# A change to a kernel

A Trainium2 kernel in Tile. Each change is traced through the code before it is run; then its result is given, and at the end why.

## The inputs

From the reference program:

~~~python
D_MODEL = 1024
BATCH = 1
SEQ = 256
DEPTH = 2
GRID_W = 64
CTX_LEN = 256
RWKV_WIDTH = D_MODEL // 2
RWKV_HEAD = 64
RWKV_HEADS = RWKV_WIDTH // RWKV_HEAD
DECAY_LORA = 64
ICLR_LORA = 64
GATE_LORA = 128
CONV_WIDTH = D_MODEL - RWKV_WIDTH
CONV_K = 3
LNX_EPS = 64e-5
DIFF_HEADS = 4
DIFF_HEAD = 64
DIFF_VHEAD = 2 * DIFF_HEAD
DIFF_WIDTH = DIFF_HEADS * DIFF_VHEAD
NA_HEADS = 8
NA_HEAD = 64
NA_WIDTH = NA_HEADS * NA_HEAD
NA_MAX_ROWS = 8
NA_COLS = 16
ROPE_BASE = 10000.0
Q_BLOCK = 128
SUBLN_EPS = 1e-5
N_GROUPS = 4
EXPERTS_PER_GROUP = 4
N_EXPERTS = N_GROUPS * EXPERTS_PER_GROUP
TOP_K_IN_GROUP = 2
D_EXPERT = 512
RMS_EPS = 1e-6
N_EVEN = (DEPTH + 1) // 2
N_ODD = DEPTH // 2
EVEN_WIDTHS = (RWKV_WIDTH, RWKV_WIDTH, RWKV_WIDTH, DECAY_LORA, DECAY_LORA, ICLR_LORA, ICLR_LORA, GATE_LORA, CONV_WIDTH, CONV_WIDTH, CONV_WIDTH)
EVEN_PROJ = sum(EVEN_WIDTHS)
ODD_PROJ = sum(ODD_WIDTHS)
kernel_name = 'hybrid_rwkv7_shortconv_diffattn_natten_hmoe'
F32 = jnp.float32
~~~

The reference program's inputs, by name, type and shape:

~~~text
x: float32 [1, 256, 1024]
c: float32 [1, 1024]
ctx: float32 [1, 256, 1024]
c_ctx: float32 [1024]
ada_w: float32 [2, 1024, 6144]
ada_b: float32 [2, 6144]
norm_g: float32 [2, 2, 1024]
final_g: float32 [1024]
ev_w_in: float32 [1, 1024, 3456]
ev_w_out: float32 [1, 1024, 1024]
ev_decay_w0: float32 [1, 2, 512]
ev_decay_up: float32 [1, 2, 64, 512]
ev_iclr_a0: float32 [1, 2, 512]
ev_iclr_up: float32 [1, 2, 64, 512]
ev_gate_up: float32 [1, 128, 512]
ev_k_k: float32 [1, 512]
ev_k_a: float32 [1, 512]
ev_r_k: float32 [1, 8, 64]
ev_lnx_w: float32 [1, 512]
ev_lnx_b: float32 [1, 512]
ev_conv_w: float32 [1, 3, 512]
od_w_in: float32 [1, 1024, 3072]
od_w_out: float32 [1, 1024, 1024]
od_lambda: float32 [1, 4, 64]
od_subln: float32 [1, 128]
od_rel_bias: float32 [1, 8, 15, 31]
moe_wg: float32 [2, 1024, 4]
moe_bg: float32 [2, 4]
moe_we: float32 [2, 1024, 16]
moe_be: float32 [2, 16]
moe_w1: float32 [2, 16, 1024, 512]
moe_w3: float32 [2, 16, 1024, 512]
moe_w2: float32 [2, 16, 512, 1024]
~~~

## The kernel

This version passes the check below. Parts that the changes do not touch are left out, as marked.

~~~python
import itertools
import math
from contextlib import ExitStack, contextmanager
import numpy as np
import concourse.bass as bass
import concourse.tile as tile
from concourse import mybir
from concourse._compat import with_exitstack
F32 = mybir.dt.float32
F32R = mybir.dt.float32r
BF16 = mybir.dt.bfloat16
I32 = mybir.dt.int32
# ... lines 13 to 15 left out
PSUM = bass.MemoryType.PSUM
DRAM = bass.MemoryType.DRAM
P = 128
D = 1024
# ... lines 20 to 31 left out
def host_consts():
# ... lines 33 to 39 left out
    c[:, C_TRI:C_TRI + 128] = p[:, None] < j[None]
    c[:, C_ONE:C_ONE + 128] = 1.0
    c[:, C_IOTA:C_IOTA + 128] = j[None]
    m = np.arange(64)
    c[:, C_PI:C_PI + 128] = 8 * (p[:, None] % 2) + j[None] // 16 == j[None] % 16
    c[:, C_BM:C_BM + 64] = (p[:, None] % 64) // 16 == m[None] // 16
    c[:, C_SMALL:C_SMALL + 4] = [4, 3, 2, 1]
    c[:, C_SMALL + 4:C_SMALL + 20] = np.arange(16)
# ... lines 48 to 55 stand in the diff
    p = np.arange(P)
    inv = np.float32(10000.0) ** (-np.arange(16, dtype=np.float32) / np.float32(16))
    t = np.arange(L)
    pos = np.stack([t // 64, t % 64]).astype(np.float32)
    ang = pos[(p % 64) // 32] * inv[p % 16][:, None]
    c[:, 0:256] = np.cos(ang)
    c[:, 256:512] = np.where(((p % 32) < 16)[:, None], -np.sin(ang), np.sin(ang))
    c[p, 512 + (p ^ 16)] = 1.0
# ... lines 64 to 77 left out
def host_arrays(x):
    names = ["x", "ctx", "ada_w", "ada_b", "norm_g", "final_g", "ev_w_in", "ev_w_out", "ev_decay_up", "ev_iclr_up",
             "ev_gate_up", "od_w_in", "od_w_out", "od_lambda", "od_subln", "moe_w1", "moe_w3", "moe_w2"]
# ... lines 81 to 90 left out
def tile_kernel(ctx: ExitStack, tc: tile.TileContext, I, out, stage=99, dbg=None):
    nc = tc.nc
    dbg = dbg or {}
    mm, act = nc.tensor.matmul, nc.scalar.activation
    V, G = nc.vector, nc.gpsimd
# ... lines 96 to 98 left out
    cp = ctx.enter_context(tc.tile_pool(name="cp", bufs=1))
    ring0 = ctx.enter_context(tc.tile_pool(name="ring", bufs=NRING))
    slots = [(ring0, "w", NRING, None)] * NRING
    turn = [0]
    halves = {}
    def unit(shape):
# ... lines 105 to 108 left out
        if half == 0:
            halves[tag] = pool.tile([P, 2, D], F32, tag=tag, name="w", bufs=n)
        t = halves[tag][:, half, :]
        return t if len(shape) == 1 else t.rearrange("p (k f) -> p k f", k=shape[0])
    es_ps = ctx.enter_context(ExitStack())
    psums = {}
    def psum(**banks):
        es_ps.close()
        psums.clear()
        pp = es_ps.enter_context(tc.tile_pool(name="pp", bufs=1, space=PSUM))
        psums.update({t: (pp, n) for t, n in banks.items()})
    dr = ctx.enter_context(tc.tile_pool(name="dr", bufs=1, space=DRAM))
# ... lines 121 to 127 left out
    def ps(nm, tag="ps"):
        pp, n = psums.get(tag) or psums["ps"]
        return pp.tile([P, 512], F32, tag=tag if tag in psums else "ps", name=nm, bufs=n)
# ... lines 131 to 144 left out
    def split(src, hi, lo):
        for inst in (act(hi, src, AF.Copy), V.tensor_tensor(lo, src, hi.bitcast(F32), op=ALU.subtract)):
            if token[0]:
                inorder(inst, token[0])
# ... lines 149 to 162 left out
    def ada_steps(l, g):
# ... lines 164 to 166 left out
        for i in range(2):
            nc.gpsimd.dma_start(abt[i:128:32], bass.AP(tensor=I["ada_b"].tensor, offset=I["ada_b"].offset + off,
                                                       ap=[[512, 4], [1, 512]]))
        acc = ps("ada", "ad")
        for k in range(8):
            for h in range(2):
                w = unit([1024])
                c0 = g * 2048 + h * 1024
                nc.sync.dma_start(w, I["ada_w"][l, k * 128:(k + 1) * 128, c0:c0 + 1024])
# ... lines 176 to 178 left out
                if (k, h) != (7, 1):
                    yield
        sb = abt
        V.tensor_tensor(sb, acc, abt, op=ALU.add)
# ... lines 183 to 188 left out
        else:
            for i in range(2):
                nc.gpsimd.dma_start(bass.AP(tensor=adaD.tensor, offset=adaD.offset + (l * 2 + i) * 6144 + g * 2048,
                                            ap=[[512, 4], [1, 512]]), sb[i:128:32])
        yield
    def ada_group(l, g):
        for _ in ada_steps(l, g):
            pass
    def bcast(pool, tag, l, i, v, bufs=1, n=D, off=0, dst=None):
        t = pool.tile([P, n], F32, tag=tag, name=tag, bufs=bufs) if dst is None else dst
        nc.gpsimd.dma_start(t, bass.AP(tensor=adaD.tensor, offset=adaD.offset + (l * 2 + i) * 6144 + v * D + off,
                                       ap=[[0, P], [1, n]]))
        return t
    def token_tile(xs, t):
        return xs[t // 2][:, t % 2, :]
    def norm_T(l, xs, npool, hhi, hlo, tags):
        xn = [cp.tile([P, 2, D], F32, tag=tg, name="xn") for tg in ("x3", "x4")]
        st = npool.tile([P, 4], F32, tag="st", name="st")
        for t in range(4):
            act(token_tile(xn, t), token_tile(xs, t), AF.Square, accum_out=st[:, t:t + 1])
        V.tensor_scalar(st, st, 1.0 / D, 1e-6, op0=ALU.mult, op1=ALU.add)
        act(st, st, AF.Sqrt)
        V.reciprocal(st, st)
        for t in range(4):
            V.tensor_scalar(token_tile(xn, t), token_tile(xs, t), st[:, t:t + 1], None, op0=ALU.mult)
        mcol = npool.tile([P, 2, 8], F32, tag="mcol", name="mcol")
        sc = adaC[:, 2:4, :, :].rearrange("p j m i -> p i (j m)")
        sh = adaC[:, 0:2, :, :].rearrange("p j m i -> p i (j m)")
        gcol = cols[:, PC["ng"] + l * 16:PC["ng"] + l * 16 + 8]
        for i in range(2):
            V.scalar_tensor_tensor(mcol[:, i, :], sc[:, i, :], 1.0, gcol, op0=ALU.add, op1=ALU.mult)
        for k in range(8):
            tp = ps("nT")
            for t in range(4):
                nc.tensor.transpose(tp[:, t * 128:(t + 1) * 128], token_tile(xn, t)[:, k * 128:(k + 1) * 128], ident)
            hf = npool.tile([P, 512], F32, tag=tags[k % 2], name="hf")
            for i in range(2):
                s = slice(256, 512) if i == 0 else slice(0, 256)
# ... lines 227 to 240 stand in the diff
            G.tensor_tensor(sc[i], sc[i], ngb, op=ALU.mult)
            G.tensor_tensor(sc[i], sc[i], ngb, op=ALU.add)
        for t in (2, 3, 0, 1):
            i, c = 1 if t < 2 else 0, slice(t * 128, t * 128 + 128)
            n, s = token_tile(xn, t), st[:, t, 0:1]
# ... lines 246 to 252 stand in the diff
            V.reciprocal(s, s)
            for g in range(2):
                hs = slice(g * 512, g * 512 + 512)
                V.scalar_tensor_tensor(n[:, hs], n[:, hs], s, sh[i][:, hs], op0=ALU.mult, op1=ALU.add)
                tp = ps("nT")
# ... lines 258 to 280 stand in the diff
            order = [(k, a) for k in range(8) for a in range(len(tiles))]
            for k, a in order if h == 0 else sorted(order, key=lambda o: (o[1], o[0])):
                c = slice(a * 128, a * 128 + 128)
                whi, wlo = ws[k]
                mm(accs[a], ohi[:, k, c], whi, start=(k == 0), stop=False)
                mm(accs[a], ohi[:, k, c], wlo, start=False, stop=False)
                mm(accs[a], olo[:, k, c], whi, start=False, stop=(k == 7))
                if k == 7:
                    t = tiles[a]
                    tt = pool.tile([P, 512], F32, tag="wt", name="wt", bufs=2)
                    V.tensor_tensor(tt, accs[a], g1[1 if t < 2 else 0], op=ALU.mult)
                    (G if h == 0 and a % 2 else V).tensor_tensor(token_tile(x1, t)[:, hs], tt, token_tile(x1, t)[:, hs],
                                                                 op=ALU.add)
                    done(a, h)
# ... lines 295 to 297 left out
    def moe(l, tiles, cap, ng, x1, pm, pn, hhi, hlo):
        NT, Z = len(tiles), 14 * cap
        nconds = 2 if l == 0 else 1
        yD = dr.tile([Z + P, D], F32, name="yD") if l == 0 else None
        hD = dr.tile([NT * P, D], F32, name=f"hD{l}")
# ... lines 303 to 311 left out
        nc.gpsimd.dma_start(rt, I["rt"][l])
        wge = rt[:, 0:160].rearrange("p (k n) -> p k n", k=8)
        lg = pm.tile([P, NT, 20], F32, name="lg")
        st = pm.tile([P, NT, 2], F32, name="st2")
        ngb = pn.tile([P, D], F32, tag="hT", name="ngb")
        nc.gpsimd.dma_start(ngb, bass.AP(tensor=I["norm_g"].tensor,
                                         offset=I["norm_g"].offset + (2 * l + 1) * D, ap=[[0, P], [1, D]]))
        sc2 = [bcast(pn, f"sc2{i}", l, i, 4) for i in range(nconds)]
        sh2 = [bcast(pn, f"sh2{i}", l, i, 3) for i in range(nconds)]
        for i in range(nconds):
            V.scalar_tensor_tensor(sc2[i], sc2[i], 1.0, ngb, op0=ALU.add, op1=ALU.mult)
        hold = {}
        def token_norm(a, h):
            t = tiles[a]
            i = 1 if t < 2 else 0
            hs_ = slice(h * 512, h * 512 + 512)
            if h == 0 and a % 2 == 0:
                hold[a // 2] = cp.tile([P, 2, D], F32, tag=("x4", "x3")[a // 2], name="hfs")
            hf, s = hold[a // 2][:, a % 2, :], st[:, a, 0:1]
            act(hf[:, hs_], token_tile(x1, t)[:, hs_], AF.Square, accum_out=st[:, a, h:h + 1])
            V.tensor_tensor(hf[:, hs_], token_tile(x1, t)[:, hs_], sc2[i][:, hs_], op=ALU.mult)
            if h == 0:
                return
            V.tensor_tensor(s, s, st[:, a, 1:2], op=ALU.add)
            V.tensor_scalar(s, s, 1.0 / D, 1e-6, op0=ALU.mult, op1=ALU.add)
# ... lines 337 to 340 left out
            for g in range(2):
                hs_ = slice(g * 512, g * 512 + 512)
# ... lines 343 to 346 left out
            acc2 = ps("rl", "rl")
            hT2 = pn.tile([P, D], F32, tag="hT", name="hT")
            for g in range(2):
                acc = ps("rT", "rT")
# ... lines 351 to 360 left out
        def route():
# ... lines 362 to 411 left out
            def rest():
                g_, s_ = T_([NT, 4], "g_"), T_([NT], "s_")
# ... lines 414 to 426 left out
                for j, f in enumerate((f1, f2)):
                    t16 = T_([NT, 16], f"t16{j}")
                    if l == 0:
# ... lines 430 to 434 left out
                        V.tensor_scalar(ra, ra, float(cap), None, op0=ALU.is_lt)
# ... lines 436 to 446 left out
                V.tensor_scalar(over, rk0, float(cap), None, op0=ALU.is_ge)
                V.tensor_tensor(over, over, comb, op=ALU.mult)
                V.tensor_scalar(cm, cm, float(cap), 16.0, op0=ALU.is_gt, op1=ALU.mult)
                V.tensor_copy(nexp, cm)
            return rest
        def experts(pe, ysb, rest, spare=None):
            N = ng * cap
            NG = 16 // ng
            groups = {}
            def lists(g):
                Pg = pe.tile([P, NT, N] if l == 0 else [P, NT, ng, 2, cap], F32R, tag="Pg", name="Pg")
                iota = cst[:, C_IOTA:C_IOTA + cap]
                for a in range(NT):
                    if l == 1:
                        V.tensor_tensor(Pg[:, a], iota[:, None, None, :].to_broadcast([P, ng, 2, cap]),
                                        rk[:, a, g * ng:(g + 1) * ng, None, None].to_broadcast([P, ng, 2, cap]),
                                        op=ALU.is_equal)
                    elif g == 0 or a % 2:
                        V.tensor_tensor(Pg[:, a].rearrange("p (e c) -> p e c", e=ng),
                                        iota[:, None, :].to_broadcast([P, ng, cap]),
                                        rk[:, a, g * ng:(g + 1) * ng, None].to_broadcast([P, ng, cap]), op=ALU.is_equal)
                    else:
                        for e in range(ng):
                            G.tensor_scalar(Pg[:, a, e * cap:(e + 1) * cap], iota, rk[:, a, g * ng + e:g * ng + e + 1],
                                            None, op0=ALU.is_equal)
                XT = [pe.tile([P, 8, N], dt, tag=f"XT{i}", name="XT", bufs=2)
                      for i, dt in enumerate((F32R, F32R) if l == 0 else (F32,))]
                groups[g] = (Pg, XT)
            def gather(g, k):
# ... lines 476 to 481 left out
                if l == 0:
                    split(acc[:, 0:N], XT[0][:, k], XT[1][:, k])
                else:
                    act(XT[0][:, k], acc[:, 0:N], AF.Copy)
            def start0(e, es_, XT):
                hs = []
                for m in ("moe_w1", "moe_w3"):
                    acc = ps("h", "h")
# ... lines 490 to 497 stand in the diff
                            mm(acc[0:cap, :], XT[0][:, k, es_], whi[:, kk_], start=(k == 0), stop=False)
                            mm(acc[0:cap, :], XT[0][:, k, es_], wlo[:, kk_], start=False, stop=False)
                            mm(acc[0:cap, :], XT[1][:, k, es_], whi[:, kk_], start=False, stop=(k == 7))
                        if hh < 3 or m == "moe_w1":
                            yield
                gg = pe.tile([P, 512], F32, tag="gg", name="gg", bufs=l + 1)
                act(gg[0:cap], hs[0], AF.Silu)
                V.tensor_tensor(gg[0:cap], gg[0:cap], hs[1], op=ALU.mult)
                yield gg
            def finish0(e, gg):
                acc = ps("gT", "gT")
                for f in range(4):
                    nc.tensor.transpose(acc[:, f * cap:(f + 1) * cap], gg[0:cap, f * 128:(f + 1) * 128],
                                        ident[0:cap, 0:cap])
                gT = [pe.tile([P, 4, cap], F32R, tag=f"gT{i}", name="gT", bufs=2) for i in range(2)]
                split(acc[:, 0:4 * cap].rearrange("p (f c) -> p f c", f=4), *gT)
                y = [ps("y0", "y"), ps("y1", "y")]
# ... lines 515 to 528 stand in the diff
                for hh in range(4):
                    ws = [wload(I[m][l, e, hh * 256:(hh + 1) * 256, :], 2, 512) for m in ("moe_w1", "moe_w3")]
                    for kk_ in range(2):
                        k = hh * 2 + kk_
                        for j in range(2):
                            mm(acc[64 * j:64 * j + 64, :], XT[0][:, k, es_], ws[j][:, kk_, :],
                               start=(k == 0), stop=(k == 7))
                    if hh < 3:
                        yield
# ... lines 538 to 540 left out
                yield gg
            def finish1(e, gg):
                acc = ps("gT", "gT")
                for f in range(4):
                    nc.tensor.transpose(acc[:, f * cap:(f + 1) * cap], gg[64:128, f * 128:(f + 1) * 128],
                                        ident[64:128, 64:128])
                gT = pe.tile([P, 4, cap], F32, tag="gT", name="gT", bufs=2)
                act(gT, acc[:, 0:4 * cap].rearrange("p (f c) -> p f c", f=4), AF.Copy)
                y = ps("y0", "y")
                for f in range(4):
                    w = unit([1024])
                    nc.sync.dma_start(w, I["moe_w2"][l, e, f * 128:(f + 1) * 128, :])
                    for h in range(2):
                        mm(y[64 * h:64 * h + 64, :], gT[:, f, :], w[:, h * 512:(h + 1) * 512],
# ... lines 555 to 557 left out
            def beyond(room):
# ... lines 559 to 564 left out
                with tc.For_i(0, n, 1) as e:
                    V.tensor_copy(oc[:, :, None], over[:, :, bass.ds(e, 1)])
                    for a, t in enumerate(tiles):
                        nc.sync.dma_start(hb, hD[a * P:(a + 1) * P, :])
                        for k in range(8):
                            acc = ps("fT", "gT")
# ... lines 571 to 573 left out
                        for f in range(4):
                            for j, m in enumerate(("moe_w1", "moe_w3")):
                                nc.sync.dma_start(wb, I[m][l, bass.ds(e, 1), :, f * 128:(f + 1) * 128]
# ... lines 577 to 584 left out
                            acc = ps("fT", "gT")
                            nc.tensor.transpose(acc[:, 0:128], gb, ident)
                            V.tensor_copy(gTb, acc[:, 0:128])
                            nc.sync.dma_start(w2b, I["moe_w2"][l, bass.ds(e, 1), f * 128:(f + 1) * 128, :]
# ... lines 589 to 591 left out
                        for h in range(2):
                            hs_ = slice(h * 512, (h + 1) * 512)
                            V.scalar_tensor_tensor(hb[:, hs_], y[h], oc[:, a:a + 1], g2[t][:, hs_],
                                                   op0=ALU.mult, op1=ALU.mult)
                            V.tensor_tensor(token_tile(x1, t)[:, hs_], hb[:, hs_], token_tile(x1, t)[:, hs_], op=ALU.add)
            def begin(e):
                g, j = divmod(e, ng)
                return start(e, slice(j * cap, (j + 1) * cap), groups[g][1])
# ... lines 600 to 607 left out
            def add_y(t, hs_, y, tt, eng=V):
                V.tensor_tensor(tt, y, g2[t][:, hs_], op=ALU.mult)
                eng.tensor_tensor(token_tile(x1, t)[:, hs_], tt, token_tile(x1, t)[:, hs_], op=ALU.add)
            def all0():
                zt = ysb[:, 1, :]
                G.memset(zt, 0.0)
                nc.gpsimd.dma_start(yD[Z:Z + P, :], zt)
                rooms = []
                order = [(2, 2), (3, 3), (0, 0), (1, 1)]
                r = slice(0, cap)
                steps = begin(0)
                for e in range(16):
                    g, j = divmod(e, ng)
                    if j == 0 and g + 1 < NG:
                        lists(g + 1)
                    if e == 15:
# ... lines 624 to 630 stand in the diff
                                G.tensor_tensor(token_tile(x1, t), y0, token_tile(x1, t), op=ALU.add)
                    else:
                        for gg in steps:
                            pass
                        token[0] = "last" if e == 14 else None
                        steps = begin(e + 1)
                        next(steps)
                        token[0] = None
                    if e == 13:
# ... lines 640 to 642 left out
                        for i in range(2):
                            acc = ps("PT", "gT")
                            for a in range(NT):
                                one = groups[NG - 1][0][:, a, N - (2 - i) * cap:N - (1 - i) * cap].bitcast(F32)
# ... lines 647 to 653 left out
                    if e < 14:
# ... lines 655 to 657 left out
                        nc.gpsimd.dma_start(yD[e * cap:(e + 1) * cap, :], o[r, :])
                    else:
                        for h in range(2):
                            weighted(y[h], sw[r, e - 14:e - 13], yhi(e - 14, h)[r], ylo(e - 14, h)[r])
                    gather_next(e)
                    if e == 12:
                        for t in [cp.tile([P, 2, D], F32, tag="x3", name="room")] + [
                                pe.tile([P, N * 8 // D, D], F32, tag=f"XT{i}", name="room", bufs=2) for i in range(2)]:
# ... lines 666 to 675 stand in the diff
                    for h in range(2):
                        acc = ps("sc", "h")
                        for i in range(2):
                            mm(acc, PT[r, i, a], yhi(i, h)[r], start=(i == 0), stop=False)
                            mm(acc, PT[r, i, a], ylo(i, h)[r], start=False, stop=(i == 1))
                        hs_ = slice(h * 512, h * 512 + 512)
                        add_y(t, hs_, acc, ysb[:, a % 2, hs_])
            def all1():
                accs = [[ps("ac", "acc") for _ in range(2)] for _ in range(2)]
                def places(g):
                    PT = pe.tile([P, ng, NT, 128], F32R, tag="PT", name="PT", bufs=2)
                    sw = pe.tile([P, ng], F32, tag="sw", name="sw", bufs=2)
                    for j in range(ng):
                        acc = ps("PT", "gT")
                        ones_ = [groups[g][0][:, a, j].rearrange("p i c -> p (i c)").bitcast(F32) for a in range(NT)]
                        for a, one in enumerate(ones_):
                            nc.tensor.transpose(acc[:, a * 128:(a + 1) * 128], one, ident)
                        for a, one in enumerate(ones_):
# ... lines 694 to 699 left out
                for e in range(16):
# ... lines 701 to 707 left out
                    if e < 15:
                        steps = begin(e + 1)
                        next(steps)
# ... lines 711 to 713 left out
                    for a in range(2):
                        for h in range(2):
                            r = slice(64 * h, 64 * h + 64)
# ... lines 717 to 721 left out
                    if e == 12:
                        rooms = []
                        for t in (cp.tile([P, 2, D], F32, tag="x3", name="room"),
                                  pe.tile([P, 2, D], F32, tag="XT0", name="room", bufs=2)):
                            rooms += [t[:, i, :] for i in range(2)]
                        beyond(rooms)
                warm(AF.Sqrt, yhi)
                for a, t in enumerate(tiles):
                    for h in range(2):
                        add_y(t, slice(h * 512, h * 512 + 512), accs[a][h],
# ... lines 732 to 736 left out
            g2t = cp.tile([P, 2, D], F32, tag="x4", name="g2t")
# ... lines 738 to 742 left out
    psum(ps=3, pj=2, lv=2, ad=1)
    ada_group(0, 0)
    es_rw = ctx.enter_context(ExitStack())
    pP = es_rw.enter_context(tc.tile_pool(name="pP", bufs=1))
    rT, kT, vT, kkn = (pP.tile([P, 4, 512], F32, tag=t, name=t) for t in ("rT", "kT", "vT", "kkn"))
# ... lines 748 to 779 left out
    def features(step):
# ... lines 781 to 786 left out
        AR = AR4[step % 4]
# ... lines 788 to 791 left out
        G.tensor_tensor(sw, Lp, sw, op=ALU.subtract)
# ... lines 793 to 808 left out
        for hp in range(2):
# ... lines 810 to 813 left out
    def gram(step):
        AR, BK = st_[step]["AR"], st_[step]["BK"]
        AT = (cp.tile([P, 2, 8, 128], F32, tag="x3", name="AT") if step % 3 == 2 else
              cp.tile([P, 2, 8, 128], F32, tag="x", name="AT", bufs=2))
# ... lines 818 to 831 left out
        for hp in range(2):
# ... lines 833 to 838 left out
    def inverse(step):
        AT = st_[step]["AT"]
        NK, Q = NK2[step % 2], Q3[step % 3]
        xs = dr.tile([8, P, 16], F32, tag="xs", name="xs", bufs=2)
        for hp in range(2):
# ... lines 844 to 847 left out
        for hp in range(2):
# ... lines 849 to 852 left out
        nc.sync.dma_start(X, bass.AP(tensor=xs.tensor, offset=xs.offset, ap=[[256, 64], [0, 2], [1, 256]]))
# ... lines 854 to 868 left out
        nc.sync.dma_start(bass.AP(tensor=xt.tensor, offset=xt.offset + 16384, ap=[[128, 128], [1, 128]]), TT)
# ... lines 870 to 884 left out
        for n, hp, rs in both:
# ... lines 886 to 889 left out
        for n, hp, rs in both:
# ... lines 891 to 894 left out
        for n, hp, rs in both:
            mm(acc[rs, n * 64:(n + 1) * 64], Y[:, n], Q[:, n, hp], start=True, stop=True)
        for hp in range(2):
# ... lines 898 to 900 left out
        for n, hp, rs in both:
# ... lines 902 to 907 left out
        for n, hp, rs in both:
            mm(acc[lo32[hp], n * 32:(n + 1) * 32], Y2[hi32[hp], n], Q[hi32[hp], n, hp, 32:64], start=True, stop=True)
        for hp, r0 in enumerate(lo32):
            act(Q[r0, :, hp, 32:64], v8(acc[r0, 0:256]), AF.Copy)
        st_[step]["Q"] = Q
    def values(step):
        AT = st_[step]["AT"]
        UV = pR2[0].tile([P, 8, 2, 64], F32, tag="UV", name="UV", bufs=2)
        for hp in range(2):
# ... lines 917 to 940 left out
    def chain(step):
# ... lines 942 to 951 left out
        for n, hp, rs, cs in both:
# ... lines 953 to 956 left out
        if step < 7:
# ... lines 958 to 960 left out
            S = pR2[0].tile([P, 512], F32, tag="S", name="S", bufs=2)
            src = acc
            if step > 0:
                V.tensor_tensor(S, acc, S0, op=ALU.add)
                src = S
# ... lines 966 to 969 left out
        for n, hp, rs, cs in both:
# ... lines 971 to 980 left out
    with ExitStack() as es:
        pA = es.enter_context(tc.tile_pool(name="pA", bufs=1))
        hh = [pA.tile([P, 4, 512], F32R, name=f"hh{i}") for i in range(3)]
        hh.append(pP.tile([P, 4, 512], F32R, tag="y", name="hh3"))
# ... lines 985 to 990 left out
        def proj(c0, n, evac):
# ... lines 992 to 994 left out
            for i in range(n):
                acc = ps("pj", "pj")
                for h in range(2):
                    whi = pA.tile([P, 4, 128], F32R, tag="whi", name="whi", bufs=3)
                    wlo = pA.tile([P, 4, 128], F32R, tag="wlo", name="wlo", bufs=3)
# ... lines 1000 to 1021 left out
        act(kkn, kkn, AF.Exp, scale=-0.5)
# ... lines 1023 to 1026 left out
        AR4.append(cp.tile([P, 8, 2, 128], F32, tag="x4", name="AR"))
# ... lines 1028 to 1057 left out
        for _ in ahead:
# ... lines 1059 to 1063 left out
    psum(ps=2, pc=2, y=1, lv=1, vt=1, ad=1)
    pR2.append(es_r2.enter_context(tc.tile_pool(name="pR2", bufs=1)))
    yT = pP.tile([P, 4, 512], F32, tag="y", name="yT")
    ahead = itertools.chain(ada_steps(1, 1), ada_steps(1, 2))
    Q3.append(pR2[0].tile([P, 8, 2, 64], F32, name="Q2"))
# ... lines 1069 to 1072 left out
    AR4.append(pR2[0].tile([P, 8, 2, 128], F32, name="AR3"))
# ... lines 1074 to 1093 left out
    def readout(half):
        hs = slice(half * 256, half * 256 + 256)
        v2 = lambda a: a.rearrange("p (q t) -> p q t", q=2)
        ts = []
        for g in range(2):
            qs = slice(2 * g, 2 * g + 2)
            acc = ps("mu")
            for q in range(2):
                mm(acc[:, q * 256:(q + 1) * 256], BO, yT[:, 2 * g + q, hs], start=True, stop=True)
            V.scalar_tensor_tensor(yT[:, qs, hs], v2(acc), -1.0 / 64, yT[:, qs, hs], op0=ALU.mult, op1=ALU.add)
            t1 = pR1.tile([P, 512], F32, tag=("Lp", "E2")[g], name="t1")
            act(v2(t1), yT[:, qs, hs], AF.Square)
# ... lines 1106 to 1108 left out
            ts.append((qs, t1, acc))
# ... lines 1110 to 1113 left out
        for qs, t1, acc in ts:
            y = yT[:, qs, hs]
            G.tensor_tensor(v2(t1), v2(t1), rT[:, qs, hs], op=ALU.mult)
            V.tensor_tensor(y, y, v2(t1), op=ALU.mult)
            V.tensor_tensor(y, y, kT[:, qs, hs], op=ALU.add)
    for step in range(8):
# ... lines 1120 to 1130 left out
        for _ in range(5):
            next(ahead, None)
# ... lines 1133 to 1137 left out
    lmb = cp.tile([P, 4, 64], F32, name="lmb")
    nc.scalar.dma_start(lmb, bass.AP(tensor=I["od_lambda"].tensor, offset=I["od_lambda"].offset,
                                     ap=[[0, P], [1, 256]]))
    lam = cp.tile([P, 2], F32, name="lam")
# ... lines 1142 to 1146 left out
    V.tensor_scalar(lam[:, 0:1], lam[:, 0:1], -LI, None, op0=ALU.add)
    slb = cp.tile([P, P], F32, name="slb")
    nc.scalar.dma_start(slb, bass.AP(tensor=I["od_subln"].tensor, offset=I["od_subln"].offset, ap=[[0, P], [1, P]]))
    V.tensor_scalar(slb, slb, 1.0 - LI, None, op0=ALU.mult)
    skew = dr.tile([8, 7, 64, 127], F32, name="skew")
    for h in range(8):
        nc.gpsimd.dma_start(skew[h], bass.AP(tensor=I["relb"].tensor, offset=I["relb"].offset + (h * 15 + 4) * 127,
                                             ap=[[127, 7], [0, 64], [1, 127]]))
# ... lines 1155 to 1160 stand in the diff
        x1 = [cp.tile([P, 2, D], F32, tag="x", name="x1", bufs=2) for _ in range(2)]
        for i, nm in enumerate(("ctx", "x")):
            nc.gpsimd.dma_start(x1[i], I[nm][0].rearrange("(t p) d -> p t d", p=P))
        ohi = pO.tile([P, 8, 512], F32R, name="ohi")
        olo = pO.tile([P, 8, 512], F32R, name="olo")
        for j in range(4):
            cv = pO.tile([P, 512], F32, tag="cv", name="cv", bufs=1)
            nc.scalar.dma_start(cv, cvD[:, j, :])
            split(cv, ohi[:, 4 + j, :], olo[:, 4 + j, :])
            split(yT[:, j, :], ohi[:, j, :], olo[:, j, :])
# ... lines 1171 to 1177 stand in the diff
            nc.sync.dma_start(dbg["x1"][:, 2 * i:2 * i + 2, :], x1[i])
    if stage <= 3:
        return
    psum(ps=1, h=3, ga=1, gT=1, y=2)
    with tc.tile_pool(name="pe0", bufs=1) as pe:
        ysb = pP.tile([P, 2, D], F32, tag="y", name="ysb")
        with more_ring(*[(pe, "w", 3, None)] * 3):
            def spare():
                a, b, c = (pP.tile([P, 4, 512], F32R, tag=t, name="spare") for t in ("vT", "kkn", "rT"))
# ... lines 1187 to 1196 stand in the diff
            nc.sync.dma_start(dbg["x2"][:, 2 * i:2 * i + 2, :], x1[i])
    if stage <= 4:
        return
    Wd = I["od_w_in"][0]
    es_m = ctx.enter_context(ExitStack())
    pm = es_m.enter_context(tc.tile_pool(name="pm1", bufs=1))
    mhi = pm.tile([P, 2, D], F32R, name="mhi")
    pX = es_m.enter_context(tc.tile_pool(name="pX", bufs=1))
    def xtile(shape, dt=F32):
        return pX.tile([P] + shape, dt, tag="w", name="xw", bufs=NX)
    es_n = ctx.enter_context(ExitStack())
    pB = es_n.enter_context(tc.tile_pool(name="pB", bufs=1))
    nqT = pB.tile([P, 4, 256], F32, name="nqT")
    nkT = pB.tile([P, 4, 512], F32, name="nkT")
    nv = pB.tile([P, 4, 512], F32, name="nv")
    ohi = pB.tile([P, 8, 256], F32R, name="ohi1")
    olo = pB.tile([P, 8, 256], F32R, name="olo1")
    def transpose4(src, dst):
        acc = ps("t4", "t4")
        for k in range(4):
            nc.tensor.transpose(acc[:, k * 128:(k + 1) * 128], src[:, k * 128:(k + 1) * 128], ident)
        act(dst, acc.rearrange("p (k q) -> p k q", k=4), AF.Copy)
    with ExitStack() as es:
        pA = es.enter_context(tc.tile_pool(name="pA1", bufs=1))
# ... lines 1221 to 1244 stand in the diff
                acc = ps("pj", "pj")
                for k in range(8):
                    mm(acc[:, 0:n], whi[:, k, :], khi[k][:, 512 - n:], start=(k == 0), stop=False)
                    mm(acc[:, 0:n], whi[:, k, :], klo[k][:, 512 - n:], start=False, stop=False)
                    mm(acc[:, 0:n], wlo[:, k, :], khi[k][:, 512 - n:], start=False, stop=(k == 7))
                evac(i, acc)
        def proj_tok(c0, dst):
# ... lines 1252 to 1259 stand in the diff
                    for t in range(4):
                        c = slice(t * 128, t * 128 + 128)
                        mm(accs[t], khi[k][:, c], whi[:, kk_], start=(k == 0), stop=False)
                        mm(accs[t], khi[k][:, c], wlo[:, kk_], start=False, stop=False)
                        mm(accs[t], klo[k][:, c], whi[:, kk_], start=False, stop=(k == 7))
            for t in range(4):
                act(dst(t), accs[t], AF.Copy)
# ... lines 1267 to 1283 stand in the diff
        for qt in range(2):
            qs = slice(qt * 128, qt * 128 + 128)
            ob = pA.tile([P, 512], F32, tag="ob", name="ob", bufs=2)
            for h in range(4):
                es_ = []
                sm = pA.tile([P, 4], F32, tag="sm", name="sm", bufs=4)
                for m in range(2):
                    rs = slice(64 * m, 64 * m + 64)
# ... lines 1292 to 1295 left out
                    e_ = pA.tile([P, 512], F32, tag=f"e{m}", name=f"e{m}", bufs=2)
                    act(e_, acc, AF.Exp, scale=0.125, bias=sm[:, m:m + 1], accum_out=sm[:, 2 + m:3 + m])
                    es_.append(e_)
# ... lines 1299 to 1302 left out
                wT = pA.tile([P, 4, 128], F32, tag="wT", name="wT", bufs=2)
                transpose4(es_[0], wT)
                oacc = ps("do", "t4")
                for k in range(4):
                    mm(oacc[:, 0:128], wT[:, k, :], dv[:, k, h * 128:(h + 1) * 128],
                       start=(k == 0), stop=(k == 3))
                act(ob[:, h * 128:(h + 1) * 128], oacc[:, 0:128], AF.Copy)
            ss = pA.tile([P, 4], F32, tag="ss", name="ss", bufs=2)
            sq = pA.tile([P, 512], F32, tag="wT", name="sq", bufs=2)
            for h in range(4):
                act(sq[:, h * 128:(h + 1) * 128], ob[:, h * 128:(h + 1) * 128], AF.Square, accum_out=ss[:, h:h + 1])
            V.tensor_scalar(ss, ss, 1.0 / 128, 1e-5, op0=ALU.mult, op1=ALU.add)
            act(ss, ss, AF.Sqrt)
            V.reciprocal(ss, ss)
# ... lines 1317 to 1330 stand in the diff
            pTs = []
# ... lines 1332 to 1342 stand in the diff
                    sm = pT.tile([P, 2], F32, tag="sn", name="sn", bufs=4)
                    V.tensor_reduce(sm[:, 0:1], s_, axis=AX, op=ALU.max)
                    V.tensor_scalar(sm[:, 0:1], sm[:, 0:1], -1.0, None, op0=ALU.mult)
# ... lines 1346 to 1360 stand in the diff
            split(nT, ohi[:, 4 + q, :], olo[:, 4 + q, :])
        psum(ps=1, wo=2, rT=2, rl=1)
# ... lines 1363 to 1372 stand in the diff
    if stage <= 5:
        return
    psum(ps=1, acc=4, h=2, y=1)
    with tc.tile_pool(name="pe1", bufs=1) as pe:
        fg = cp.tile([P, 2, D], F32, tag="x", name="fg", bufs=2)[:, 0, :]
        nc.scalar.dma_start(fg, bass.AP(tensor=I["final_g"].tensor, offset=I["final_g"].offset, ap=[[0, P], [1, D]]))
        with more_ring(*[(pe, "w", NE1, None)] * NE1):
# ... lines 1380 to 1382 left out
    es_rw.close()
    st = cp.tile([P, 2, 2], F32, name="stf")
    sq = cp.tile([P, 2, D], F32, tag="x3", name="sq")
    for t in range(2):
        xt_, s = x1[1][:, t, :], st[:, t, 0:1]
        for h in range(2):
            hs = slice(h * 512, h * 512 + 512)
            act(sq[:, t, hs], xt_[:, hs], AF.Square, accum_out=st[:, t, h:h + 1])
            (V if h else G).tensor_tensor(xt_[:, hs], xt_[:, hs], fg[:, hs], op=ALU.mult)
        V.tensor_tensor(s, s, st[:, t, 1:2], op=ALU.add)
        V.tensor_scalar(s, s, 1.0 / D, 1e-6, op0=ALU.mult, op1=ALU.add)
        act(s, s, AF.Sqrt)
        V.reciprocal(s, s)
        for h in range(2):
            hs = slice(h * 512, h * 512 + 512)
            if h:
                act(xt_[:, hs], xt_[:, hs], AF.Copy, scale=s)
            else:
                V.tensor_scalar(xt_[:, hs], xt_[:, hs], s, None, op0=ALU.mult)
            (nc.sync if h else nc.scalar).dma_start(out[t * P:(t + 1) * P, hs], xt_[:, hs])
def kernel(**inputs):
# ... lines 1404 to 1406 left out
    arrays, I = {}, {}
    for name, a in host_arrays({k: np.asarray(v) for k, v in inputs.items()}).items():
        arrays[f"in_{name}_dram"] = a
        I[name] = nc.dram_tensor(f"in_{name}_dram", a.shape, mybir.dt.from_np(a.dtype), kind="ExternalInput").ap()
    o = nc.dram_tensor("out_0_dram", (1, L, D), F32, kind="ExternalOutput").ap()
    with tile.TileContext(nc) as tc:
        tile_kernel(tc, I, o[0])
    return _run(nc, [arrays], core_ids=[0]).results[0]["out_0_dram"]
~~~

## The check

Each version is built for the chip and then run in the instruction-level simulator with its race detector on. The run must end, and the outputs must be finite and agree with the reference within bounds. A version can fail by a data race, a semaphore race, a deadlock, NaN or inf, wrong values, a read of memory that it has not written, or a refusal by the build. The simulator fills memory that was never written with NaN and refuses most reads of bytes that still belong to an earlier tile. Tile gives a tile its slot at its first write; tiles of one tag take their slots in the order in which the code first writes them, while other ready work may be reordered; a deadlock over slots is found when the kernel is built. The race detector takes semaphore waits and drains, with what follows from them, as order. Queue order serves between TensorE's matmuls and transposes, except in the row-tile case below; on another engine it does not order a compute instruction's write after an earlier compute instruction's read, whatever the distance. It also counts as data races, when nothing orders them, two engines on one PSUM bank and 32-partition quadrant, reads included; two matmuls from different row tiles of one tiling mode into one bank and quadrant; and two Pool instructions in which different Q7 cores both read or both write the same 16 partitions, the cores being counted from each operand's start partition. A wait on an engine's compute instruction covers its earlier compute instructions. Most reads of SBUF or PSUM bytes last written under another tensor's name are refused, padding included.

## Change 1, to the kernel above

~~~diff
--- before.py
+++ after.py
@@ -48,8 +48,7 @@
     return c
 NRING = 5
 NX = 3
-NW1 = 6
-NE1 = 9
+NE1 = 3
 NC1 = 704
 def host_consts1():
     c = np.zeros((P, NC1), np.float32)
@@ -227,14 +226,13 @@
                 act(hf[:, s], tp[:, s], AF.Identity, scale=mcol[:, i, k:k + 1], bias=sh[:, i, k:k + 1])
             split(hf, hhi[k], hlo[k])
         return xn
-    def norm_T1(x, npool, khi, klo):
-        st = npool.tile([P, 4, 2], F32, name="st")
-        xn = [cp.tile([P, 2, D], F32, tag=tg, name="xn") for tg in ("x3", "x4")]
-        ngb = xn[0][:, 1, :]
+    def norm_T1(x, pool, khi, klo):
+        st = pool.tile([P, 4, 2], F32, name="st")
+        xn = [cp.tile([P, 2, D], F32, tag=tg, name="xn") for tg in ("x4", "x3")]
+        ngb = xn[1][:, 1, :]
         nc.scalar.dma_start(ngb, bass.AP(tensor=I["norm_g"].tensor, offset=I["norm_g"].offset + 2 * D,
                                          ap=[[0, P], [1, D]]))
-        sc, sh = [[t[:, i, :] for i in range(2)] for t in (npool.tile([P, 2, D], F32, tag=tg, name=tg, bufs=2)
-                                                           for tg in ("XT0", "XT1"))]
+        sc, sh = [[pW.tile([P, D], F32, tag=tg, name=tg, bufs=3) for i in range(2)] for tg in ("whi", "wlo")]
         for i in range(2):
             bcast(None, None, 1, i, 1, dst=sc[i])
             bcast(None, None, 1, i, 0, dst=sh[i])
@@ -246,7 +244,7 @@
             for h in range(2):
                 hs = slice(h * 512, h * 512 + 512)
                 act(n[:, hs], token_tile(x, t)[:, hs], AF.Square, accum_out=st[:, t, h:h + 1])
-                G.tensor_tensor(n[:, hs], token_tile(x, t)[:, hs], sc[i][:, hs], op=ALU.mult)
+                (V if h else G).tensor_tensor(n[:, hs], token_tile(x, t)[:, hs], sc[i][:, hs], op=ALU.mult)
             V.tensor_tensor(s, s, st[:, t, 1:2], op=ALU.add)
             V.tensor_scalar(s, s, 1.0 / D, 1e-6, op0=ALU.mult, op1=ALU.add)
             act(s, s, AF.Sqrt)
@@ -258,23 +256,21 @@
                 for k in range(4):
                     nc.tensor.transpose(tp[:, k * 128:(k + 1) * 128], n[:, (4 * g + k) * 128:(4 * g + k + 1) * 128], ident)
                 split(tp.rearrange("p (k t) -> p k t", k=4), khi[g][:, :, c], klo[g][:, :, c])
-        return xn
-    def out_proj(l, Wo, tiles, pool, ohi, olo, x1, done, late=None):
+            if t == 3:
+                yield xn
+        yield
+    def split_tiles():
+        return (pW.tile([P, 2, 512], F32R, tag=t, name=t, bufs=3) for t in ("whi", "wlo"))
+    def out_proj(l, Wo, tiles, pool, ohi, olo, x1, done, late):
         for h in range(2):
             hs = slice(h * 512, h * 512 + 512)
             g1 = [bcast(pool, f"g1{i}", l, i, 2, n=512, off=h * 512) for i in range(2 if l == 0 else 1)]
             ws = []
             for kh in range(4):
                 w = wload(Wo[kh * 256:(kh + 1) * 256, hs], 2, 512)
-                for kk_ in range(2):
-                    k = 2 * kh + kk_
-                    if late and h and k > 3:
-                        whi, wlo = late(k)
-                    else:
-                        whi, wlo = (pool.tile([P, 512], F32R, tag=t, name=t, bufs=NW1 if late else 8)
-                                    for t in ("whi", "wlo"))
-                    split(w[:, kk_, :], whi, wlo)
-                    ws.append((whi, wlo))
+                whi, wlo = late if (h, kh) == (1, 3) else split_tiles()
+                split(w, whi, wlo)
+                ws += [(whi[:, i], wlo[:, i]) for i in range(2)]
             if h:
                 warm(AF.Sqrt, ws[-1][0])
             accs = [ps("wo", "wo") for _ in tiles]
@@ -490,8 +486,7 @@
                     hs.append(acc[0:cap, :])
                     for hh in range(4):
                         w = wload(I[m][l, e, hh * 256:(hh + 1) * 256, :], 2, 512)
-                        whi = pe.tile([P, 2, 512], F32R, tag="whi", name="whi", bufs=3)
-                        wlo = pe.tile([P, 2, 512], F32R, tag="wlo", name="wlo", bufs=3)
+                        whi, wlo = split_tiles()
                         split(w, whi, wlo)
                         for kk_ in range(2):
                             k = hh * 2 + kk_
@@ -515,14 +510,12 @@
                 for f in range(4):
                     w = unit([1024])
                     nc.sync.dma_start(w, I["moe_w2"][l, e, f * 128:(f + 1) * 128, :])
-                    whi = pe.tile([P, 1024], F32R, tag="whi", name="w2hi", bufs=3)
-                    wlo = pe.tile([P, 1024], F32R, tag="wlo", name="w2lo", bufs=3)
-                    split(w, whi, wlo)
+                    whi, wlo = split_tiles()
+                    split(w.rearrange("p (h c) -> p h c", h=2), whi, wlo)
                     for h in range(2):
-                        hs_ = slice(h * 512, (h + 1) * 512)
-                        mm(y[h][0:cap, :], gT[0][:, f, :], whi[:, hs_], start=(f == 0), stop=False)
-                        mm(y[h][0:cap, :], gT[0][:, f, :], wlo[:, hs_], start=False, stop=False)
-                        mm(y[h][0:cap, :], gT[1][:, f, :], whi[:, hs_], start=False, stop=(f == 3))
+                        mm(y[h][0:cap, :], gT[0][:, f, :], whi[:, h], start=(f == 0), stop=False)
+                        mm(y[h][0:cap, :], gT[0][:, f, :], wlo[:, h], start=False, stop=False)
+                        mm(y[h][0:cap, :], gT[1][:, f, :], whi[:, h], start=False, stop=(f == 3))
                 return [y[h][0:cap, :] for h in range(2)]
             def start1(e, es_, XT):
                 acc = ps("h", "h")
@@ -624,7 +617,7 @@
                         for n, gg in enumerate(steps):
                             if n > 2:
                                 a, t = order[n - 3]
-                                y0, y1 = rooms[2 * a:2 * a + 2]
+                                y0, y1 = rooms[2 * (n - 3):2 * (n - 3) + 2]
                                 inorder(act(y0, y0, AF.Copy, scale=wk[:, 0, a:a + 1]))
                                 inorder(V.scalar_tensor_tensor(y0, y1, wk[:, 1, a:a + 1], y0, op0=ALU.mult, op1=ALU.add))
                                 inorder(V.tensor_tensor(y0, y0, g2[t], op=ALU.mult))
@@ -666,10 +659,10 @@
                             rooms += [t[:, i, :] for i in range(t.shape[1])]
                         beyond(rooms)
                     if e == 13:
-                        for a, t in order:
+                        for n, (a, t) in enumerate(order):
                             for j in range(2):
                                 nc.gpsimd.indirect_dma_start(
-                                    out=rooms[2 * a + j], out_offset=None, in_=yD,
+                                    out=rooms[2 * n + j], out_offset=None, in_=yD,
                                     in_offset=bass.IndirectOffsetOnAxis(ap=idx[:, j, a:a + 1], axis=0))
                 warm(AF.Sqrt, yhi(1, 1)[r])
                 for a, t in order:
@@ -1155,6 +1148,7 @@
     es_r2.close()
     es_r1.close()
     psum(ps=1, wo=4, rT=2, rl=1)
+    pW = es_rw.enter_context(tc.tile_pool(name="pW", bufs=1))
     es_m = ctx.enter_context(ExitStack())
     pm = es_m.enter_context(tc.tile_pool(name="pm0", bufs=1))
     with tc.tile_pool(name="pO", bufs=1) as pO:
@@ -1171,7 +1165,8 @@
         hh = [pP.tile([P, 2, D], F32R, tag=t, name="hh") for t in ("vT", "kkn", "rT", "kT")]
         hhi, hlo = ([hh[2 * i + a // 2][:, a % 2, :] for a in range(4)] for i in range(2))
         token_norm, route, experts = moe(0, [0, 1, 2, 3], 96, 4, x1, pm, pO, hhi, hlo)
-        out_proj(0, I["ev_w_out"][0], [0, 1, 2, 3], pO, ohi, olo, x1, token_norm)
+        out_proj(0, I["ev_w_out"][0], [0, 1, 2, 3], pO, ohi, olo, x1, token_norm,
+                 [pO.tile([P, 2, 512], F32R, name=f"late{i}") for i in range(2)])
         rest = route()
     if "x1" in dbg:
         for i in range(2):
@@ -1187,10 +1182,6 @@
                 return (lambda i, h: a[:, 2 * i + h]), (lambda i, h: b[:, 2 * i + h]), \
                     c[:, 0:2, :].rearrange("p i (a t) -> p i a t", a=4)
             experts(pe, ysb, rest, spare)
-        psum(ps=2, pj=4, t4=2)
-        kt = [[pP.tile([P, 4, 512], F32R, tag=t, name=t) for t in tags] for tags in (("rT", "kT"), ("vT", "kkn"))]
-        khi, klo = ([t[k // 4][:, k % 4, :] for k in range(8)] for t in kt)
-        xn = norm_T1(x1, pe, *kt)
     es_m.close()
     if "x2" in dbg:
         for i in range(2):
@@ -1221,24 +1212,18 @@
         dqT = xtile([4, 256])
         dkT = [xtile([2, 512]) for _ in range(2)]
         dv = pP.tile([P, 4, 512], F32, tag="y", name="dv")
-        Bm = [t.rearrange("p a (h r c) -> p (a h) r c", r=4, c=64) for t in xn]
+        kt = [[pP.tile([P, 4, 512], F32R, tag=t, name=t) for t in tags] for tags in (("rT", "kT"), ("vT", "kkn"))]
+        khi, klo = ([t[k // 4][:, k % 4, :] for k in range(8)] for t in kt)
+        norm = norm_T1(x1, pA, *kt)
+        xn = next(norm)
         c1 = pA.tile([P, NC1], F32, name="c1")
         nc.scalar.dma_start(c1, I["cst1"])
-        for qt in range(2):
-            for rl in range(2):
-                for rk_ in range(4):
-                    src = bass.AP(tensor=skew.tensor, offset=skew.offset + (rk_ - 2 * qt - rl + 3) * 64 * 127 + 63,
-                                  ap=[[126, 64], [7 * 64 * 127, 8], [1, 64]])
-                    nc.gpsimd.dma_start(Bm[qt][64 * rl:64 * rl + 64, :, rk_, :], src)
-            G.tensor_tensor(Bm[qt].rearrange("p h r c -> p (h r) c"), Bm[qt].rearrange("p h r c -> p (h r) c"),
-                            c1[:, 640:704][:, None, :].to_broadcast([P, 32, 64]), op=ALU.add)
         def proj1(c0, n, evac):
             for i in range(4):
                 if i % 2 == 0:
                     ws = [wload(Wd[h * 512:(h + 1) * 512, c0 + i * 128:c0 + i * 128 + 256], 4, 256)
                           for h in range(2)]
-                whi = pA.tile([P, 8, 128], F32R, tag="whi", name="whi", bufs=2)
-                wlo = pA.tile([P, 8, 128], F32R, tag="wlo", name="wlo", bufs=2)
+                whi, wlo = (t.rearrange("p a (k f) -> p (a k) f", f=128) for t in split_tiles())
                 for h in range(2):
                     split(ws[h][:, :, (i % 2) * 128:(i % 2 + 1) * 128], whi[:, 4 * h:4 * h + 4, :],
                           wlo[:, 4 * h:4 * h + 4, :])
@@ -1252,8 +1237,7 @@
             accs = [ps("pv", "pj") for _ in range(4)]
             for h in range(4):
                 w = wload(Wd[h * 256:(h + 1) * 256, c0:c0 + 512], 2, 512)
-                whi = pA.tile([P, 2, 512], F32R, tag="whi", name="vhi", bufs=2)
-                wlo = pA.tile([P, 2, 512], F32R, tag="wlo", name="vlo", bufs=2)
+                whi, wlo = split_tiles()
                 split(w, whi, wlo)
                 for kk_ in range(2):
                     k = 2 * h + kk_
@@ -1267,17 +1251,28 @@
         def rope(x):
             acc = ps("rp", "t4")
             mm(acc[:, 0:256], c1[:, 512:640], x, start=True, stop=True)
-            t = pA.tile([P, 256], F32, tag="rt_", name="rt_", bufs=2)
+            t = pA.tile([P, 256], F32, tag="rt_", name="rt_", bufs=1)
             V.tensor_tensor(t, acc[:, 0:256], c1[:, 256:512], op=ALU.mult)
             V.tensor_tensor(x, x, c1[:, 0:256], op=ALU.mult)
             V.tensor_tensor(x, x, t, op=ALU.add)
         def ev_dq(i, acc):
             act(dqT[:, i, :], acc[:, 0:256], AF.Copy)
             rope(dqT[:, i, :])
+            if i == 1:
+                next(norm)
         def ev_dk(i, acc):
             act(dkT[i // 2][:, i % 2, :], acc, AF.Copy)
             rope(dkT[i // 2][:, i % 2, 256:512])
         proj1(0, 256, ev_dq)
+        Bm = [t.rearrange("p a (h r c) -> p (a h) r c", r=4, c=64) for t in xn]
+        for qt in range(2):
+            for rl in range(2):
+                for rk_ in range(4):
+                    src = bass.AP(tensor=skew.tensor, offset=skew.offset + (rk_ - 2 * qt - rl + 3) * 64 * 127 + 63,
+                                  ap=[[126, 64], [7 * 64 * 127, 8], [1, 64]])
+                    nc.gpsimd.dma_start(Bm[qt][64 * rl:64 * rl + 64, :, rk_, :], src)
+            G.tensor_tensor(Bm[qt].rearrange("p h r c -> p (h r) c"), Bm[qt].rearrange("p h r c -> p (h r) c"),
+                            c1[:, 640:704][:, None, :].to_broadcast([P, 32, 64]), op=ALU.add)
         proj1(1536, 256, lambda i, acc: act(nqT[:, i, :], acc[:, 0:256], AF.Copy))
         proj1(512, 512, ev_dk)
         proj_tok(1024, lambda t: dv[:, t, :])
@@ -1317,14 +1312,15 @@
             for h in range(4):
                 hs = slice(h * 128, (h + 1) * 128)
                 V.scalar_tensor_tensor(ob[:, hs], ob[:, hs], ss[:, h:h + 1], slb, op0=ALU.mult, op1=ALU.mult)
-            oT = pA.tile([P, 4, 128], F32, tag="oT", name="oT", bufs=1)
+            oT = pA.tile([P, 4, 128], F32, tag="wT", name="oT", bufs=2)
             transpose4(ob, oT)
             split(oT, ohi[:, 0:4, qs], olo[:, 0:4, qs])
         proj1(2048, 512, lambda i, acc: act(nkT[:, i, :], acc, AF.Copy))
         proj_tok(2560, lambda t: nv[:, t, :])
     es_x = ctx.enter_context(ExitStack())
     es_x.enter_context(more_ring(*[(pX, "w", NX, None)] * NX,
-                                 *[(pP, tag, 1, h) for tag in ("rT", "kT", "vT", "kkn", "y") for h in range(2)]))
+                                 *[(pP, tag, 1, h) for tag in ("rT", "kT", "vT", "kkn", "y") for h in range(2)],
+                                 *[(pW, t, 3, None) for t in ("whi", "wlo") for _ in range(3)]))
     psum(ps=3, t4=2, no=1, wo=2)
     with tc.tile_pool(name="pT", bufs=1) as pT:
         for q in range(4):
@@ -1332,11 +1328,14 @@
             for hp in range(2):
                 h = 2 * q + hp
                 rs = slice(64 * hp, 64 * hp + 64)
+                s2 = pW.tile([P, 2, 512], F32, tag="whi", name="s_", bufs=3)
+                pTt = pW.tile([P, 2, 4, 128], F32, tag="wlo", name="pTt", bufs=3)
+                pTs.append(pTt)
                 for qt in range(2):
                     qs = slice(qt * 128, qt * 128 + 128)
                     acc = ps("ns")
                     mm(acc, nqT[rs, q, qs], nkT[rs, q, :], start=True, stop=True)
-                    s_ = pT.tile([P, 512], F32, tag="whi", name="s_", bufs=NW1)
+                    s_ = s2[:, qt]
                     act(s_[:, 0:256], acc[:, 0:256], AF.Copy, scale=0.125)
                     V.scalar_tensor_tensor(s_[:, 256:512], acc[:, 256:512], 0.125,
                                            Bm[qt][:, h].rearrange("p r c -> p (r c)"), op0=ALU.mult, op1=ALU.add)
@@ -1346,15 +1345,13 @@
                     act(s_, s_, AF.Exp, bias=sm[:, 0:1], accum_out=sm[:, 1:2])
                     V.reciprocal(sm[:, 1:2], sm[:, 1:2])
                     V.tensor_scalar(s_, s_, sm[:, 1:2], None, op0=ALU.mult)
-                    pTt = pT.tile([P, 4, 128], F32, tag="wlo", name="pTt", bufs=NW1)
-                    transpose4(s_, pTt)
-                    pTs.append(pTt)
+                    transpose4(s_, pTt[:, qt])
             acc_o = ps("no", "no")
             for qt in range(2):
                 for k in range(4):
                     for hp in range(2):
                         mm(acc_o[64 * hp:64 * hp + 64, qt * 128:qt * 128 + 128],
-                           nv[:, k, (2 * q + hp) * 64:(2 * q + hp) * 64 + 64], pTs[2 * hp + qt][:, k, :],
+                           nv[:, k, (2 * q + hp) * 64:(2 * q + hp) * 64 + 64], pTs[hp][:, qt, k, :],
                            start=(k == 0), stop=(k == 3))
             nT = pT.tile([P, 256], F32, tag="nT", name="nT", bufs=2)
             act(nT, acc_o[:, 0:256], AF.Copy)
@@ -1363,10 +1360,8 @@
         mlo = cp.tile([P, 2, D], F32R, tag="x3", name="mlo")
         token_norm, route, experts = moe(1, [2, 3], 64, 4, x1, pm, pT, [mhi[:, a, :] for a in range(2)],
                                          [mlo[:, a, :] for a in range(2)])
-        lt = [pB.tile([P, 4, 512], F32R, tag=t, name="wlate") for t in ("nkT", "nv")]
-        def late(k):
-            return tuple(t[:, k - 4, :] for t in lt)
-        out_proj(1, I["od_w_out"][0], [2, 3], pT, ohi, olo, x1, token_norm, late)
+        out_proj(1, I["od_w_out"][0], [2, 3], pT, ohi, olo, x1, token_norm,
+                 [pB.tile([P, 2, 512], F32R, tag=t, name="late") for t in ("nqT", "nkT")])
         rest = route()
     es_n.close()
     dump("x3", x1[1])
~~~

### Trace

1. The hunks, in order.
 - Constants: `NW1` is gone, `NE1` goes from 9 to 3.
 - `norm_T1`: becomes a generator; `xn` tags become ("x4","x3"); `ngb` moves to `xn[1][:, 1, :]`; `sc`/`sh` are [P, D] tiles of pW tags whi and wlo.
 - Squares hunk: the `sc` product alternates V and G.
 - `split_tiles` is new; `out_proj` takes pairs from it, and `late` for (h, kh) == (1, 3).
 - `start0` and `finish0`: weights come from pW.
 - `all0`: `rooms` is indexed by position n in both the gather and the use.
 - pW is opened in `es_rw`; pO gets `late0`/`late1`.
 - After `experts`: `psum(ps=2, pj=4, t4=2)`, `kt`, `khi`/`klo` and the norm call are removed.
 - pA1: `kt` and `norm` are created here, the Bm loads move after `proj1(0, 256, ev_dq)`, and whi/wlo come from pW.
 - `rt_` bufs 1; `oT` shares tag wT.
 - The ring gains six pW entries; the natten loop pairs its score and transpose tiles in pW.
 - The second `out_proj` gets `late` in pB tags nqT, nkT.

2. Names. `NW1` was used in `out_proj`, in `s_` and in `pTt`; all three uses are replaced. `pW` is assigned in `tile_kernel` before the first `out_proj` call, so the closures find it. It goes on `es_rw` above pP after `es_r2.close()` and `es_r1.close()`. `es_m` is opened after it, and its first use closes before the second opens. The name question closes at `pW = es_rw.enter_context(...)`.

3. Generator. In order t = 2, 3, 0, 1 the first `next(norm)` runs t=2 and t=3 and then `yield xn`. The second, in `ev_dq` at i == 1, runs t=0 and t=1 and reaches the bare `yield`. The first projection has n=256 and reads `khi[k][:, 512 - n:]`, columns 256 to 511, which t=2,3 write. `proj1(512, 512, ...)` reads all 512, after the second step. Does `ngb` clash with token 3, which also lies in `xn[1][:, 1]`? Both `sc[i]` take `ngb` before `for t in (2, 3, 0, 1)`, so the overwrite is only a tracked write after read.

4. pW slots in the norm. Tag whi receives sc[0], sc[1], then whi for i=0, which fills three slots. whi for i=1 needs sc[0]'s, last read at t=3 (`i = 0` for t ≥ 2), already traced. whi for i=2 can take sc[1]'s or i=0's; sc[1] is last read at t=1, inside `ev_dq(1)`. The same holds for sh in wlo. No cycle appears here.

5. First `out_proj`, h=0. Four pairs are needed from three slots. The matmul order at h=0 is k outer, so after k=0,1 over all four tokens the first pair is free and kh=3 can be split. At h=1 the order is token outer, so all four pairs live together: three from pW plus `late`. The count fits, provided h=0's pairs are released, and they are, by k=7. Shapes: `split(w, whi, wlo)` is [P,2,512] on each side.

6. `finish0`: `w.rearrange("p (h c) -> p h c", h=2)` is [P,2,512], and `whi[:, h]` are the same 512 columns as the old `hs_`. Rooms: the gather of order[n] lands in `rooms[2 * n + j]`, and the use at step n reads `rooms[2 * (n - 3)...]` for `order[n - 3]`. Both indices agree.

7. Space. pO loses 8 × 2 KiB × 2 = 32 KiB and pW plus `late` give 24 + 8 = 32 KiB. pe0 loses 24 KiB against pW's 24. pA1 loses 16 (whi, wlo), 2 (oT) and 1 (one rt_), and gains 24 and the small st: about +5 KiB. The total cannot be formed, since pool contents are left out. pT loses 24 KiB against 24. pe1 falls by 24 KiB in its ring.

8. PSUM. The removed block includes `psum(ps=2, pj=4, t4=2)`. Which configuration holds in pA1 now? The last call before it is `psum(ps=1, h=3, ga=1, gT=1, y=2)`. Between `experts(pe, ysb, rest, spare)` and `dqT = xtile([4, 256])` every line is printed: `es_m.close()`, the dump, `Wd`, pm1, mhi, pX, pB, `transpose4`, pA1. None calls `psum`. The line offsets agree: hunk 1187 starts at 1182 and drops four lines, hunk 1221 starts at 1212, so nothing was inserted between. The added lines of pA1 hold no call either. The next one is `psum(ps=3, t4=2, no=1, wo=2)`, after pA1 closes.

9. What `ps` does then. `pp, n = psums.get(tag) or psums["ps"]` and `tag=tag if tag in psums else "ps"`: for "pj" and "t4" the tag becomes "ps" with bufs n = 1. There is no KeyError; everything in pA1 shares one bank.

10. First trips. In `norm_T1` each tp is transposed into, split, then released: one bank suffices. In `proj1`, i=0, acc takes 24 matmuls, `act(dqT...)` reads it, and then `rope` takes the bank for its own matmul. One tile lives at a time, merely serial. `proj1(1536, ...)` and `proj1(512, ...)` are the same.

11. `proj_tok(1024, ...)`. `accs = [ps("pv", "pj") for _ in range(4)]` gives four tiles A0 to A3, all tag "ps", bufs 1. Loop h=0, kk_=0, k=0: t=0 writes A0 with start=True, which takes the only slot. t=1 writes A1, its first write, which needs a slot. A0 is released only after all its accessors: its matmuls at k=1 up to k=7 (`stop=(k == 7)`) and the later `act(dst(t), accs[t], AF.Copy)`.

12. Could the scheduler run A0's remaining matmuls ahead of A1's? If TensorE stays in code order, A1 blocks at once. If other ready work may pass, A0's k=1 to 7 need all four weight pairs, held in pW with three slots. At h=3 the fourth whi needs the first pair released, but that pair is still to be read by A1, A2 and A3 at k=0,1 (`mm(accs[t], khi[k][:, c], whi[:, kk_], ...)`). A1 waits for A0's bank, A0 waits for the h=3 weights, and those wait for A1. The loop closes under either ordering; middle trips h=1,2 do not break it.

13. Remaining places. In the second `out_proj` the ring now also draws `w` units from pW tags whi and wlo, from which the split pairs come. At h=1 a `w` landing there behind three held pairs would wait, if TensorE stays in code order, for token-outer matmuls queued behind ones that need it. Whether the turn lands there depends on the unit code left out, so it stays open. The paired natten tiles index consistently: `pTs[hp][:, qt, k, :]` against `transpose4(s_, pTt[:, qt])`. `late` in nqT is [P,2,512], 4 KiB, equal to the [4,256] tile there, and nqT is last read in the q loop.

14. Weighing. The lost `psum(ps=2, pj=4, t4=2)` leaves four accumulators open together on one slot, on every schedule, and step 12 shows a second path closed too. This is a wait for slots that never ends, found when the kernel is built. The roughly 5 KiB growth of pA1 is a lesser chance of a space refusal, and the ring question of step 13 would be a deadlock only if TensorE stayed in code order. The forecast is a slot deadlock at the first `proj_tok`.

Verdict before the run: it deadlocks (chance of passing: 3 in 100).

### Result

The version deadlocked.

~~~text
DeadlockException: Deadlock detected!
Tile w_11293 (needed by I-11294, InstDMACopy from kernel.py::139) is waiting for a slot of tag 'rT' of pool 'pP' (bufs=1); all of that tag's slots are held by rT_9186.
Tile w_11315 (needed by I-11316, InstDMACopy from kernel.py::545) is waiting for a slot of tag 'vT' of pool 'pP' (bufs=1); all of that tag's slots are held by vT_9188.
Tile w_11308 (needed by I-11309, InstDMACopy from kernel.py::545) is waiting for a slot of tag 'kT' of pool 'pP' (bufs=1); all of that tag's slots are held by kT_9187.
Tile w_11346 (needed by I-11347, InstDMACopy from kernel.py::139) is waiting for a slot of tag 'kkn' of pool 'pP' (bufs=1); all of that tag's slots are held by kkn_9189.
Tile w_10941 (needed by I-10942, InstDMACopy from kernel.py::139) is waiting for a slot of tag 'w' (without tag= or offset=, a tile's tag is its name) of pool 'pX' (bufs=3); all of that tag's slots are held by xw_9182, xw_9183, xw_9184.
Tile whi_9874 (needed by I-9876, InstActivation from kernel.py::145) is waiting for a slot of tag 'whi' (without tag= or offset=, a tile's tag is its name) of pool 'pW' (bufs=3); all of that tag's slots are held by whi_9784, whi_9814, whi_9844.
Tile pv_9779 (needed by I-9791, InstMatmult from kernel.py::1246) is waiting for a slot of tag 'ps' of pool 'pp' (bufs=1); all of that tag's slots are held by pv_9778.
Tile w_10332 (needed by I-10333, InstDMACopy from kernel.py::139) is waiting for a slot of tag 'w' (without tag= or offset=, a tile's tag is its name) of pool 'ring' (bufs=5); all of that tag's slots are held by w_10192, w_10194, w_10260, w_10262, w_9872.
If the tiles on a line above must be live at the same time, raise bufs= for their tag or give some of them another tag.
  line 1407, in kernel: with tile.TileContext(nc) as tc:
~~~

## Trying a fix

Steps 8, 11 and 12 found it: pv_9779 is A1, pv_9778 is A0 on the one 'ps' slot, and whi_9874 is the fourth weight tile behind whi_9784, whi_9814 and whi_9844. The removed `psum(ps=2, pj=4, t4=2)` must return before pA1.

~~~diff
--- before.py
+++ after.py
@@ -1209,4 +1209,5 @@
         act(dst, acc.rearrange("p (k q) -> p k q", k=4), AF.Copy)
     with ExitStack() as es:
+        psum(ps=2, pj=4, t4=2)
         pA = es.enter_context(tc.tile_pool(name="pA1", bufs=1))
         dqT = xtile([4, 256])
~~~

Tag 'pj' again gives A0 to A3 four banks, so the first weight pair is freed after k=1 and the fourth can be split. The total is 2 + 4 + 2 = 8 banks, the whole PSUM. The norm and rope keep banks of their own. Risks are the growth of pA1 by about 5 KiB and weight units of the second `out_proj` landing in pW; neither shows in the message, so a pass is likely. Chance of passing: 88 in 100.

The patched version passed the check.

The pass confirms that the lost call was the fault and that the eight banks and the pool sizes fit; the patched version was not run on a chip. The patch cures the fault by restoring the bank split that the lines had before the change, and the rest of the change stays. No other printed place needs mending. No run tested the change's other hunks one at a time, so none is proven alone.

## Why change 1 failed

A PSUM tile's slots come from the `psum` call last made, and accumulators in tiles of their own that are open together need as many slots as there are of them. In `ps`, a tag absent from that call falls back without an error to "ps" and its count. Before the change the call inside the removed block, made just before the norm, set the counts for the whole of pA1 as well; the norm moved there and the call did not.

On a chip. The build stops while the instructions are being ordered, so no program exists and nothing reaches a chip.

The trace in hindsight. Steps 8 to 12 decided it, and they hold. Step 7 could form no total because pool contents are left out; the pass of the patched version settles that the roughly 5 KiB more in use while pA1 is open fits. Step 7 and the text of the fix are wrong to count this as growth of pA1: that pool gives up 19 KiB and gains only the small st, and the 24 KiB belong to pW, which stays open beside it. It also settles step 13, left open on the unit code: in the patched version the ring entries in pW cause no deadlock in the second `out_proj`.

To carry over. When a block is moved into a later scope, check each line of it for a call that sets up shared state, here `psum(...)`, and count the accumulator tiles open together against the banks that the last remaining call gives, a fallback tag included.
